# A change to a kernel

A Trainium2 kernel in Tile. Each change is traced through the code before it is run; then its result is given, and at the end why.

## The inputs

From the reference program:

~~~python
D_MODEL = 2048
BATCH = 1
SEQ = 256
DEPTH = 1
D_RNN = 2048
N_RNN_BLOCKS = 8
RNN_BLOCK = D_RNN // N_RNN_BLOCKS
CONV_WIDTH = 4
LRU_C = 8.0
N_Q_HEADS = 32
N_KV_HEADS = 4
HEAD_DIM = 64
Q_GROUP = N_Q_HEADS // N_KV_HEADS
WINDOW = 128
ATTN_BLOCK = 128
ROPE_THETA = 10000.0
D_FF = 4 * D_MODEL
RMS_EPS = 1e-6
NEG_INF = -1e30
IN_SPLITS = (D_RNN, D_RNN, N_Q_HEADS * HEAD_DIM, N_KV_HEADS * HEAD_DIM, N_KV_HEADS * HEAD_DIM, D_MODEL, D_MODEL)
IN_OFFSETS = tuple(int(o) for o in np.cumsum(IN_SPLITS)[:-1])
D_IN = int(sum(IN_SPLITS))
Q_CHUNK = 128
A_CONFIGS = ((128, 1), (512, 4), (2048, 16))
N_A_GROUPS = len(A_CONFIGS)
A_HEADS_PER_GROUP = 4
A_HEADS = N_A_GROUPS * A_HEADS_PER_GROUP
A_BLOCK = 128
B_HEADS = 8
MOBA_BLOCK = 256
MOBA_TOPK = 3
C_KV_HEADS = 3
C_GROUP = 4
C_HEADS = C_KV_HEADS * C_GROUP
CMP_STRIDE = 16
CMP_LEN = 2 * CMP_STRIDE
CMP_HIDDEN = 128
SLC_BLOCK = 64
SLC_TOPN = 16
WIN = 512
FORCE_SCORE = 1e9
N_HEADS = A_HEADS + B_HEADS + C_HEADS
def setup_inputs(seed=0):
    out = dict(first_inputs(seed))
    for name, value in second_inputs(seed + 1).items():
        if name != "x":
            out[name + "_2"] = value
    return out
def setup_inputs(seed=0):
    import zlib
    import numpy as np
    out = dict(_drawn_inputs(seed))
    spreads = {}
    factors = {'b_rg_a': 8.0,
     'b_rg_x': 8.0,
     'attn_sinks': 3.353,
     'norm_attn_2': 4.933,
     'conv_b_2': 6.184,
     'norm_mlp_2': 5.65}
    for name, (base, spread) in spreads.items():
        noise = np.random.default_rng([zlib.crc32(name.encode()), seed]).standard_normal(out[name].shape)
        drawn = base * np.exp(spread * noise) if base else spread * noise
        out[name] = __import__('jax').numpy.asarray(drawn.astype(out[name].dtype))
    for name, factor in factors.items():
        out[name] = (out[name] * factor).astype(out[name].dtype)
    return out
~~~

## The kernel

This version passes the check below. Parts that the changes do not touch are left out, as marked.

~~~python
import math
from contextlib import ExitStack
import numpy as np
import concourse.bass as bass
import concourse.tile as tile
from concourse import mybir
from concourse.masks import make_identity
from concourse._compat import with_exitstack
F32 = mybir.dt.float32
F32R = mybir.dt.float32r
I32 = mybir.dt.int32
AF = mybir.ActivationFunctionType
ALU = mybir.AluOpType
PSUM = bass.MemoryType.PSUM
D, S, P, DH = 2048, 256, 128, 64
EPS = 1e-6
NEG = -1e30
BIG = 3.0e38
A_W, B_W = 2304, 1536
C_BASE = A_W + B_W
FF2 = 5632
A_CONFIGS = ((128, 1), (512, 4), (2048, 16))
FF2_PARTS = (6, 6, 5, 5)
GELU_C = math.sqrt(2.0 / math.pi)
PAIRED = ([(o, k) for k in range(5) for o in range(2)] + [(0, 5), (0, 6), (0, 7), (1, 5), (1, 6), (1, 7)])
MADE_AT = (0, 1, 2, 3, 4, 6, 7, 8)
PC = {}
_n = 0
for _name, _w in (("g_mix_pre", 16), ("g_mix_post", 16), ("g_mlp_pre", 16), ("g_mlp_post", 16),
                  ("g_attn2", 16), ("g_mlp2", 16), ("g_final", 16), ("conv_w", 64), ("conv_b", 16),
                  ("b_rg_a", 16), ("b_rg_x", 16), ("lam", 16), ("conv2_w", 264), ("conv2_b", 88),
                  ("inv_freq", 1), ("sgn", 1)):
    PC[_name] = _n
    _n += _w
NPC = _n
def q_heads(j):
    return (j, 8 + j) if j < 8 else (8 + j, 16 + j)
def ar(a, n):
    return np.arange(a, a + n)
def head_cols(base, heads):
    return np.concatenate([ar(base + h * DH, DH) for h in heads])
def make_plan():
    plan = []
    def group(key, src, cols, kps):
        for kp in kps:
            plan.append((src, [key], 2 * kp, cols))
    def tall(name, src, kts):
        blocks = [((name, m), kt) for m in range(12, 16) for kt in kts]
        for i in range(0, len(blocks), 8):
            plan.append((src, blocks[i:i + 8], None, None))
    def paired(g0, g1, src, cols0, cols1):
        for o, kp in PAIRED:
            group((g0, g1)[o], src, (cols0, cols1)[o], (kp,))
    paired(("yr", 0), ("yr", 1), "w_in", ar(2048, 512), ar(2560, 512))
    for g in range(2, 4):
        group(("yr", g), "w_in", ar(2048 + 512 * g, 512), range(8))
    def around_gates(key, cols, n):
        for kp in range(8):
            group(key, "w_in", cols, (kp,))
            if n >= 0 and kp in (1, 4):
                k = n + (kp == 4)
                plan.append((("w_rg", k), [("rg", k)], 0, ar(0, 512)))
    for g in range(4):
        group(("xr", g), "w_in", ar(512 * g, 512), range(8))
        cols = np.concatenate([head_cols(4096, q_heads(j)) for j in range(4 * g, 4 * g + 4)])
        around_gates(("q", g), cols, 2 * g - 2)
    around_gates(("kv", 0), ar(6144, 512), 6)
    for g in range(4):
        group(("gr", g), "w_in", ar(6656 + 512 * g, 512), range(8))
        group(("pr", g), "w_rnn_proj", ar(512 * g, 512), range(8))
    for g in range(4):
        group(("ga", g), "w_in", ar(8704 + 512 * g, 512), range(8))
        group(("pa", g), "w_attn_proj", ar(512 * g, 512), range(8))
    for g in range(3):
        group(("wo", g), "w_out", ar(512 * g, 512), range(8))
    tall("wo", "w_out", range(16))
    for c in range(4):
        if c == 0:
            paired(("up", 0, 0), ("up", 0, 1), "w_mlp_up", ar(0, 512), ar(512, 512))
        for g in range(2 if c == 0 else 0, 4):
            group(("up", c, g), "w_mlp_up", ar(2048 * c + 512 * g, 512), range(8))
        for g in range(4 if c < 3 else 3):
            group(("dn", c, g), "w_mlp_down", ar(512 * g, 512), range(8 * c, 8 * c + 8))
    tall("dn", "w_mlp_down", range(48, 64))
    qc, kvc = C_BASE, C_BASE + 768
    def kv(i, h):
        return ar(kvc + i * 192 + h * DH, DH)
    c0 = np.concatenate([kv(0, 0), kv(0, 1), kv(0, 2), kv(1, 0), kv(1, 1), kv(1, 2), kv(2, 0), kv(4, 0)])
    c1 = np.concatenate([kv(2, 1), kv(4, 1), kv(2, 2), kv(4, 2), ar(qc, 256)])
    c2 = ar(qc + 256, 512)
    cv = np.concatenate([ar(kvc + 3 * 192, 192), ar(kvc + 5 * 192, 192), ar(kvc + 1152, 36)])
    paired(("c", 0), ("c", 1), "w_in_2", c0, c1)
    group(("c", 2), "w_in_2", c2, range(8))
    group(("cv", 0), "w_in_2", cv, range(8))
    for g in range(3):
        group(("a", g), "w_in_2", ar(768 * g, 512), range(8))
    av = np.concatenate([ar(768 * g + 512, 256) for g in range(3)])
    for g in range(2):
        group(("av", g), "w_in_2", av[384 * g:384 * g + 384], range(8))
    group(("b", 0), "w_in_2", ar(A_W, 512), range(8))
    group(("b", 1), "w_in_2", ar(A_W + 512, 512), range(8))
    group(("bv", 0), "w_in_2", ar(A_W + 1024, 512), range(8))
    for g in range(2):
        group(("wo2", g), "w_out_2", ar(512 * g, 512), (5, 6, 7, 0, 1, 2))
    for g in range(2):
        group(("wo2", g), "w_out_2", ar(512 * g, 512), (3, 4))
    for g in range(2, 4):
        group(("wo2", g), "w_out_2", ar(512 * g, 512), range(8))
    i0 = 0
    for c, n in enumerate(FF2_PARTS):
        for i in range(i0, i0 + n):
            group(("up2", i), "w_up_2", np.concatenate([ar(256 * i, 256), ar(FF2 + 256 * i, 256)]), range(8))
        e = i0 + n
        for g, kps in ((0, range(i0, e - 1)), (1, range(i0, e - 2)), (0, (e - 1,)), (1, (e - 2, e - 1)),
                       (2, range(i0, e)), (3, range(i0, e if c < 3 else i0))):
            group(("dn2", c, g), "w_down_2", ar(512 * g, 512), kps)
        i0 += n
    tall("dn2", "w_down_2", range(2 * (i0 - n), 2 * i0))
    return plan
PLAN = make_plan()
KIND = ["big" if c[3] is None or len(c[3]) == 512 else c[1][0][0] for c in PLAN]
NBIG = KIND.count("big")
SPLIT_AHEAD, RAW_BUFS = 4, 4
NHALF = 60
SLOT_NS = 2600.0
WARM = (9, 6, 6)
SIDE_NS = 500.0
BUDGET = 0.92
class Meter:
    def __init__(self, engine, fixed, rate):
        self.engine, self.fixed, self.rate, self.ns = engine, fixed, rate, 0.0
    def __getattr__(self, name):
        f = getattr(self.engine, name)
        def call(*args, **kw):
            out = kw.get("out", args[0] if args else None)
            n = 1
            for d in out.shape[1:]:
                n *= d
            self.ns += self.fixed + n * self.rate * (2 if name == "tensor_tensor_scan" else 1)
            return f(*args, **kw)
        return call
@with_exitstack
def two_block_kernel(ctx, tc, xT, pos, wbig, wcv, wav, par, sinks, tblT, onehot, tmask, mask1,
                     cmask, cw1, cw2, cpe, out):
    nc = tc.nc
    DVE, ACT, POOL, PE = nc.vector, nc.scalar, nc.gpsimd, nc.tensor
    DVE, ACT = Meter(DVE, 70.0, 1.05), Meter(ACT, 180.0, 0.84)
    const = ctx.enter_context(tc.tile_pool(name="const", bufs=1))
    ring = ctx.enter_context(tc.tile_pool(name="ring", bufs=1))
    halves = ctx.enter_context(tc.tile_pool(name="halves", bufs=NHALF))
    misc = ctx.enter_context(tc.tile_pool(name="misc", bufs=1))
    psum = ctx.enter_context(tc.tile_pool(name="psum", bufs=1, space=PSUM))
    dram = ctx.enter_context(tc.tile_pool(name="dram", bufs=1, space=bass.MemoryType.DRAM))
    ctx.enter_context(tc.manual_schedule())
    uid = [0]
    def nm(s):
        uid[0] += 1
        return f"{s}_{uid[0]}"
    def half(dt=F32, shape=(P, 2, S)):
        return halves.tile(list(shape), dt, tag="half", name=nm("half"))
    def mt(shape, tag, bufs=1, dt=F32):
        return misc.tile(shape, dt, tag=tag, bufs=bufs, name=nm(tag))
    def ps(tag, bufs):
        return psum.tile([P, 512], F32, tag=tag, bufs=bufs, name=nm(tag))
    def b2(ap):
        return ap[:, None, :].to_broadcast([P, 2, S])
    NS = len(PLAN)
    crit, pre, post, work = ([[] for _ in range(NS + 32)] for _ in range(4))
    first, last = {}, {}
    nmat = {}
    for i, (_, blocks, k0, _) in enumerate(PLAN):
        for bl in blocks:
            key = bl if k0 is not None else bl[0]
            first.setdefault(key, i)
            last[key] = i
            nmat[key] = nmat.get(key, 0) + (2 if k0 is not None else 1)
    tall_keys = {bl[0] for _, blocks, k0, _ in PLAN if k0 is None for bl in blocks}
    side, reuse, prev = {}, {}, None
    turns = ([], [])
    for _, blocks, k0, _ in PLAN:
        for bl in blocks:
            key = bl if k0 is not None else bl[0]
            if key not in side:
                side[key] = 1 - side[prev] if prev else 0
                turns[side[key]].extend([key] * (1 if key in tall_keys else 2))
            prev = key
    for turn in turns:
        for key, again in zip(turn, turn[2:] + [None] * 2):
            reuse.setdefault(key, first[again] if again else NS + 31)
    par_t = const.tile([P, NPC], F32, name="par_t")
    pos_i = half(I32, (P, S))
    snk = const.tile([P, 32], F32, name="snk")
    nsnk = const.tile([P, 32], F32, name="nsnk")
    msk1 = const.tile([P, S], F32, name="msk1")
    cmk = const.tile([P, 2, 2, 16], F32, name="cmk")
    ident = const.tile([P, P], F32, name="ident")
    identS = const.tile([P, P], F32, name="identS")
    ones = const.tile([P, 1], F32, name="ones")
    x3 = [mt([P, 3, S], "x3", 2) for _ in range(2)]
    CQ, SQ, CK = (x3[0][:, i, :] for i in range(3))
    SK, nz, rst = (x3[1][:, i, :] for i in range(3))
    hba = const.tile([P, 16], F32, name="hba")
    hbx = const.tile([P, 16], F32, name="hbx")
    c4 = const.tile([P, 16], F32, name="c4")
    nc4 = const.tile([P, 16], F32, name="nc4")
    halfpi = const.tile([P, 1], F32, name="halfpi")
    pads = [const.tile([P, 2, 260], F32, name=f"pad{i}") for i in range(2)]
    u_dram = dram.tile([32, 384], F32, name="u_dram")
    def col(name, i=0):
        c = PC[name] + i
        return par_t[:, c:c + 1]
    x_in = [half() for _ in range(8)]
    NG = PC["conv_w"]
    nc.scalar.dma_start(par_t[:, :NG], par[:, :NG])
    warm = const.tile([P, 1], F32, name="warm")
    DVE.memset(warm, 0.0)
    ACT.activation(warm, warm, AF.Copy)
    raws, highs, splits, srcs = {}, {}, {}, []
    cnt = {"big": 0, "cv": 0, "av": 0}
    for k, c in zip(KIND, PLAN):
        srcs.append((k, cnt[k], 512 if k == "big" else len(c[3])))
        cnt[k] += 1
    def halved(i):
        return (slice(0, 1), slice(1, 2)) if i == 0 else (slice(0, 2),)
    def issue_dma(i):
        if i >= NS:
            return
        k, n, w = srcs[i]
        t = ring.tile([P, 2, 512], F32, tag="raw", bufs=RAW_BUFS, name=nm("raw"))
        ap = {"big": wbig, "cv": wcv, "av": wav}[k][n]
        for a in halved(i):
            nc.sync.dma_start(t[:, a, :w], ap[:, a, :])
        raws[i] = t
    def issue_high(i):
        if i >= NS:
            return
        w = srcs[i][2]
        highs[i] = H = ring.tile([P, 2, 512], F32R, tag="wH", bufs=SPLIT_AHEAD + 1, name=nm("wH"))
        for a in halved(i):
            ACT.activation(H[:, a, :w], raws[i][:, a, :w], AF.Copy)
    def issue_low(i):
        if i >= NS:
            return
        w = srcs[i][2]
        t, H = raws.pop(i), highs.pop(i)
        L = ring.tile([P, 2, 512], F32R, tag="wL", bufs=SPLIT_AHEAD, name=nm("wL"))
        for a in halved(i):
            DVE.tensor_tensor(L[:, a, :w], t[:, a, :w], H[:, a, :w].bitcast(F32), op=ALU.subtract)
        splits[i] = (H, L)
        issue_dma(i + RAW_BUFS)
    for k in range(8):
        nc.sync.dma_start(x_in[k], xT[:, 2 * k:2 * k + 2, :])
        for i in range(2 * k, min(2 * k + 2, RAW_BUFS)):
            issue_dma(i)
    nhigh = nlow = 0
    POOL.memset(ones, 1.0)
    make_identity(nc, ident)
    DVE.tensor_scalar(identS, ident, 9.0 / 64.0, None, op0=ALU.mult)
    POOL.memset(halfpi, math.pi / 2)
    for t in pads:
        POOL.memset(t[:, :, 0:4], 0.0)
    def keep_warm(n):
        t = ps("sc", 2)
        for _ in range(n):
            PE.matmul(t[:, :P], ident, ident, start=True, stop=True)
    keep_warm(WARM[0])
    def split_act(src, H, L, scale=None):
        s = 1.0 if scale is None else scale
        ACT.activation(H, src, AF.Copy, scale=s)
        Hf = H.bitcast(F32)
        if scale is None:
            DVE.tensor_tensor(L, src, Hf, op=ALU.subtract)
        else:
            DVE.scalar_tensor_tensor(L, src, s, Hf, op0=ALU.mult, op1=ALU.subtract)
    class SumSq:
        def __init__(self):
            self.acc = None
            self.tail = []
        def add(self, src, tail=False):
            t = half(shape=src.shape)
            ACT.activation(t, src, AF.Square)
            if tail:
                self.tail.append(t)
            elif self.acc is None:
                self.acc = t
            elif len(src.shape) == 2:
                POOL.tensor_tensor(self.acc[:, 0, :], self.acc[:, 0, :], t, op=ALU.add)
            else:
                POOL.tensor_tensor(self.acc, self.acc, t, op=ALU.add)
        def fold(self):
            POOL.tensor_tensor(self.acc[:, 0, :], self.acc[:, 0, :], self.acc[:, 1, :], op=ALU.add)
        def stats(self):
            self.ps = ps("sc", 2)
            tiles = [self.acc[:, 0, :]] + self.tail
            for i, t in enumerate(tiles):
                for b in range(2):
                    PE.matmul(self.ps[:, b:b + 1], t[:, b * P:(b + 1) * P], ones, start=i == 0 and b == 0,
                              stop=i == len(tiles) - 1, skip_group_check=True)
        def rsqrt(self):
# ... lines 300 to 311 left out
        def bcast(self):
            self.pr = ps("sc", 2)
            for b in range(2):
                PE.matmul(self.pr[:, b * P:(b + 1) * P], self.y[:, b:b + 1].to_broadcast([P, P]), identS,
                          start=True, stop=True)
        def finish(self):
            self.R, self.rT = mt([P, S], "R", 2), mt([P, 2], "rT", 2)
            ACT.activation(self.R, self.pr[:, :S], AF.Copy)
            DVE.tensor_scalar(self.rT, self.y, 9.0 / 64.0, None, op0=ALU.mult)
    def norm_at(s, ss, after=None):
        pre[s].append(ss.fold)
        post[s].append(ss.stats)
        pre[s + 1].append(ss.rsqrt)
        post[s + 1].append(ss.bcast)
        pre[s + 2].insert(0, ss.finish)
        if after:
            pre[s + 2].insert(1, after)
    banks, rhs, done = {}, {}, {}
    moving = {"cv": 420, "av": 384, "bv": 512}
    def product(o, w, x, first_, last_):
        PE.matmul(o, w[0], x[0], start=first_, stop=False, skip_group_check=True)
        PE.matmul(o, w[0], x[1], start=False, stop=False, skip_group_check=True)
        PE.matmul(o, w[1], x[0], start=False, stop=last_, skip_group_check=True)
    def matmuls(i):
        _, blocks, k0, _ = PLAN[i]
        HL = splits.pop(i)
        for n, bl in enumerate(blocks if k0 is None else blocks * 2):
# ... lines 339 to 348 left out
            if k0 is None:
                w = [t.rearrange("p a b -> p (a b)")[:, n * P:(n + 1) * P] for t in HL]
                product(bk[0][:, :S], w, x, f, l)
                continue
            for m in range(0 if kind in moving else (2 if kind == "kv" else 4)):
                product(bk[m // 2][:, (m % 2) * S:(m % 2 + 1) * S], [t[:, n, m * P:(m + 1) * P] for t in HL], x,
                        f and m % 2 == 0, l)
            if kind == "kv" or kind in moving:
                for b in range(2):
                    if kind == "kv":
                        o, wc, st = bk[1][:, b * S:(b + 1) * S], slice(S, 512), f and b == 0
                    else:
                        o, wc, st = bk[b][:, :moving[kind]], slice(0, moving[kind]), f
                    product(o, [t[:, b * P:(b + 1) * P] for t in x], [t[:, n, wc] for t in HL], st, l)
    def on_evac(key, fn, at=None, need=NS + 31, table=None, rest=None):
        def run():
            for b, t in enumerate(banks.pop(key)):
                yield from fn(b, t)
            if rest:
                yield need
                for b in range(2):
                    yield from rest(b)
        s = last[key] + 1 if at is None else at
        if table:
            table[s].append(lambda: [None for _ in run()])
        else:
            work[s].append((min(need, reuse[key]), run))
    def on_work(s, need, run):
        work[s].append((need, run))
    queue = []
    def run_queue(due, until=0.0):
        queue.sort(key=lambda q: q[0])
        while queue and (queue[0][0] <= due or max(DVE.ns, ACT.ns) < until):
            need = next(queue[0][1], StopIteration)
            if need is StopIteration:
                queue.pop(0)
            elif need is not None:
                queue[0][0] = need
                queue.sort(key=lambda q: q[0])
    def view(t):
        return t.rearrange("p (a t) -> p a t", a=2)
# ... lines 390 to 392 left out
    def prod1(k):
        H, L = h1[k]
        for m in range(2):
            split_act(x_in[k][:, m, :], H[:, m, :], L[:, m, :], col("g_mix_pre", 2 * k + m))
        ss1.add(x_in[k])
    for k in range(8):
        crit[MADE_AT[k]].append(lambda k=k: prod1(k))
    def pick(lst):
        return lambda key, kt: (lst[kt // 2][0][:, kt % 2, :], lst[kt // 2][1][:, kt % 2, :])
    for kind in ("yr", "xr", "q", "kv", "gr", "ga"):
        rhs[kind] = pick(h1)
    def setup_pos():
# ... lines 405 to 471 left out
    def t5_build():
        oh = half(shape=(32, 384))
        tb = mt([32, 32], "t5b")
        mk = half(shape=(32, 384))
        nc.sync.dma_start(oh, onehot)
        nc.sync.dma_start(tb, tblT)
        nc.sync.dma_start(mk, tmask)
        return oh, tb, mk
    t5 = {}
    pre[10].append(lambda: t5.update(x=t5_build()))
    def t5_mm():
        oh, tb, mk = t5["x"]
        t5["ps"] = p = ps("sc", 2)
        PE.matmul(p[:32, :384], tb, oh, start=True, stop=True)
    def t5_out():
        oh, tb, mk = t5["x"]
        DVE.tensor_tensor(oh, t5["ps"][:32, :384], mk, op=ALU.add)
        POOL.dma_start(u_dram, oh)
    post[14].append(t5_mm)
    pre[15].append(t5_out)
    def bias_tile(h):
        t = half(shape=(P, S))
        nc.sync.dma_start(t, bass.AP(tensor=u_dram.tensor, offset=u_dram.offset + h * 384,
                                  ap=[[1, P], [1, S]]))
        return t
    gy = {}
    def load_small():
        nc.sync.dma_start(par_t[:, NG:], par[:, NG:])
        nc.sync.dma_start(pos_i, bass.AP(tensor=pos.tensor, offset=pos.offset, ap=[[0, P], [1, S]]))
        nc.sync.dma_start(snk, bass.AP(tensor=sinks.tensor, offset=sinks.offset, ap=[[0, P], [1, 32]]))
        nc.sync.dma_start(msk1, mask1)
        nc.sync.dma_start(cmk, cmask)
    pre[5].append(load_small)
    def gelu_steps(dst, t, tmp):
        ACT.activation(tmp, t, AF.Square)
        yield
        DVE.tensor_scalar(tmp, tmp, 0.044715, 1.0, op0=ALU.mult, op1=ALU.add)
        DVE.tensor_tensor(tmp, tmp, t, op=ALU.mult)
        yield
        ACT.activation(tmp, tmp, AF.Tanh, scale=GELU_C)
        yield
        DVE.scalar_tensor_tensor(dst, tmp, 1.0, t, op0=ALU.add, op1=ALU.mult)
        yield
    def gelu_into(dst, t, tmp):
        for _ in gelu_steps(dst, t, tmp):
            pass
    def ev_yr(g):
        def fn(b, t):
            gy[2 * g + b] = z = half()
            DVE.tensor_tensor(z, view(t), b2(ss1.R), op=ALU.mult)
            yield
        def rest(b):
            z = gy[2 * g + b]
            yield from gelu_steps(z, z, half())
        return fn, rest
# ... lines 527 to 530 left out
    def ev_xr(g):
        def fn(b, t):
            DVE.tensor_tensor(pads[b][:, :, 4:260], view(t), b2(ss1.R), op=ALU.mult)
            yield
        def rest(b):
# ... lines 536 to 546 left out
            H, L = half(F32R), half(F32R)
# ... lines 548 to 556 left out
    def ev_rg(n):
        st = {}
        def fn(b, t):
            th = half()
            bias = hbx if b else hba
            for m in range(2):
                f = 2 * n + m
                ACT.activation(th[:, m, :], view(t)[:, m, :], AF.Tanh, bias=bias[:, f:f + 1], scale=0.5)
                yield
            st[b] = th
            if b == 1:
                xfs.pop(n)
        def lru1():
            a, v = half(), half()
            for m in range(2):
# ... lines 572 to 575 left out
                yield
            sq = st.pop(0)
            ACT.activation(sq, a, AF.Square)
            yield
# ... lines 580 to 583 left out
            yield
            DVE.scalar_tensor_tensor(st[1], st[1], 1.0, xf.pop(n), op0=ALU.add, op1=ALU.mult)
            st["a"], st["v"] = a, v
            yield
        def lru2():
# ... lines 589 to 591 left out
            for m in range(2):
                DVE.tensor_tensor_scan(v[:, m, :], a[:, m, :], ix[:, m, :], 0.0, op0=ALU.mult, op1=ALU.add)
                yield
            g = gy.pop(n)
            DVE.scalar_tensor_tensor(g, v, 0.5, g, op0=ALU.mult, op1=ALU.mult)
            yield
            H, L = half(F32R), half(F32R)
# ... lines 599 to 603 left out
    def lru_pair(n):
        for k in (n, n + 1):
            yield from lru[k][1]()
        for k in (n, n + 1):
            v = lru[k][3]["v"]
            ACT.activation(v, v, AF.Sqrt, scale=0.25)
        yield
        for k in (n, n + 1):
            yield from lru[k][2]()
    for n in range(8):
        lru[n] = ev_rg(n)
        on_evac(("rg", n), lru[n][0], need=last["rg", n] + 2)
        if n % 2:
            on_work(last["rg", n] + 2, min(last["rg", n] + 16, first["pr", 0] + n - 2), lambda n=n: lru_pair(n - 1))
    rhs["pr"] = lambda key, kt: (yrnn[kt // 2][0][:, kt % 2, :], yrnn[kt // 2][1][:, kt % 2, :])
    qT, kT, vA = {}, {}, {}
    def rope(dst, n, t, C, Sn):
        zs, t1 = half(), half()
        z = view(t)
        for q in range(4):
            a, b = 32 * q, 32 * (q ^ 1)
            ACT.activation(zs[a:a + 32], z[b:b + 32], AF.Copy)
            yield
        DVE.tensor_tensor(t1, z, b2(C), op=ALU.mult)
        yield
        DVE.tensor_tensor(zs, zs, b2(Sn), op=ALU.mult)
        yield
        POOL.tensor_tensor(t1, t1, zs, op=ALU.add)
        dst[n] = t1
    def ev_q(g):
        def fn(b, t):
            yield from rope(qT, 2 * g + b, t, CQ, SQ)
        return fn
    for g in range(4):
        on_evac(("q", g), ev_q(g))
    def ev_kv(b, t):
        if b == 0:
            yield from rope(kT, 0, t, CK, SK)
        else:
            vA[0] = v = half()
            for i in range(2):
                DVE.tensor_scalar(v[:, i, :], view(t)[:, i, :], ss1.rT[:, i:i + 1], None, op0=ALU.mult)
                yield
    on_evac(("kv", 0), ev_kv, need=last["kv", 0] + 2)
    def stack(t, o):
        r, n = slice(64 * o, 64 * o + 64), slice(64 - 64 * o, 128 - 64 * o)
        q = half(F32R)
        ACT.activation(q[r], t[r], AF.Copy)
        DVE.tensor_tensor(q[n], t[r], q[r].bitcast(F32), op=ALU.subtract)
        return q
    class Unit:
        def __init__(self, qk, v0, v1, base, T, sink=None, gate=None):
            self.qk, self.v, self.b = qk, (v0, v1), base
            self.T, self.sink, self.gate = T, sink, gate
        def scores(self):
            self.sc = ps("sc", 2)
            qk = self.qk()
            for b in range(2):
                for n, (q, k) in enumerate(qk):
                    PE.matmul(self.sc[:, b * S:(b + 1) * S], q[:, b * P:(b + 1) * P], k, start=n == 0,
                              stop=n == len(qk) - 1, skip_group_check=True)
        def exp(self):
            self.p = half(shape=(P, 388))
            nmx = mt([P, 2], "nmx", 8)
            self.den = mt([P, 2], "den", 8)
            T, p, o = self.T(), self.p, 1
            init = BIG
            if self.sink is not None:
                o = 0
                init = self.sink
                DVE.tensor_copy(p[:, 0:130:129], self.sink.to_broadcast([P, 2]))
            DVE.tensor_tensor_reduce(out=p[:, 1:129], in0=self.sc[:, 0:128], in1=T[:, 127::-1], scale=-1.0,
                                     scalar=init, op0=ALU.add, op1=ALU.min, accum_out=nmx[:, 0:1])
            DVE.tensor_tensor_reduce(out=p[:, 130:386], in0=self.sc[:, S:2 * S], in1=T[:, ::-1], scale=-1.0,
                                     scalar=init, op0=ALU.add, op1=ALU.min, accum_out=nmx[:, 1:2])
            ACT.activation(p[:, o:129], p[:, o:129], AF.Exp, bias=nmx[:, 0:1], scale=-1.0,
                           accum_out=self.den[:, 0:1])
            ACT.activation(p[:, 129 + o:386], p[:, 129 + o:386], AF.Exp, bias=nmx[:, 1:2], scale=-1.0,
                           accum_out=self.den[:, 1:2])
            self.nmx = nmx
        def scale(self, rc=None):
            if rc is None:
                rc = mt([P, 2], "rc", 4)
                DVE.reciprocal(rc, self.den)
                if self.gate is not None:
                    DVE.tensor_tensor(rc, rc, self.gate(), op=ALU.mult)
            p = self.p
            DVE.tensor_scalar(p[:, 1:129], p[:, 1:129], rc[:, 0:1], None, op0=ALU.mult)
            DVE.tensor_scalar(p[:, 130:386], p[:, 130:386], rc[:, 1:2], None, op0=ALU.mult)
        def tr(self):
            self.pt = ps("pt", 1)
            for i, c in enumerate((1, 130, 258)):
                PE.transpose(self.pt[:, i * P:(i + 1) * P], self.p[:, c:c + P], ident)
        def evpt(self):
            self.PT = half(shape=(P, 384))
            ACT.activation(self.PT, self.pt[:, :384], AF.Copy)
        def pv(self, ot, start=True, stop=True):
            r = slice(self.b, self.b + DH)
            v0, v1 = self.v
            PE.matmul(ot[r, 0:256], v0(), self.PT[:, 0:256], start=start, stop=False, skip_group_check=True)
            PE.matmul(ot[r, 128:256], v1(), self.PT[:, 256:384], start=False, stop=stop, skip_group_check=True)
    def duo(s, u0, u1, before=None, ot=None, start=True, stop=True, extra=None, done=None):
        box = ot if ot is not None else {}
        def pv():
            if start:
                box["ot"] = ps("ot", 1)
            for u in (u0, u1):
                u.pv(box["ot"], start, stop and extra is None)
            if extra:
                extra(box["ot"])
        if before:
            pre[s].append(before)
        post[s].append(u0.scores)
        pre[s + 1].append(u0.exp)
        post[s + 1].append(u1.scores)
        pre[s + 2] += [u1.exp, u0.scale]
        post[s + 2].append(u0.tr)
        pre[s + 3] += [u0.evpt, u1.scale]
        post[s + 3].append(u1.tr)
        pre[s + 4].append(u1.evpt)
        post[s + 4].append(pv)
        if done:
            pre[s + 5].append(lambda: done(box["ot"]))
    def store_split(dst, key, slot):
        def fn(ot):
            if key not in dst:
                dst[key] = (half(F32R), half(F32R))
            H, L = dst[key]
            split_act(ot[:, 0:S], H[:, slot, :], L[:, slot, :])
        return fn
    yatt = {}
    sa = first["gr", 0] + 12
    qs1, ks1 = {}, {}
    def pair(q, qm, ks, km, o):
        r = slice(64 * o, 64 * o + 64)
        q = q[:, qm, :]
        return (q, ks[o][:, km, :]), (q[r], ks["L"][r, km, :])
    def qk1(j, o):
        return pair(qs1[j // 2, o], j % 2, ks1, j // 8, o)
    def stack_q1(n):
        t = qT.pop(n)
        for o in range(2):
            qs1[n, o] = stack(t, o)
            yield
    def stack_k1():
        yield from stack_k(ks1, kT.pop(0))
    def stack_k(dst, t):
        L = dst["L"] = half(F32R)
        for o in range(2):
            r, n = slice(64 * o, 64 * o + 64), slice(64 - 64 * o, 128 - 64 * o)
            H = dst[o] = half(F32R)
            ACT.activation(H[r], t[r], AF.Copy)
            yield
            ACT.activation(H[n], t[r], AF.Copy)
            DVE.tensor_tensor(L[r], t[r], H[r].bitcast(F32), op=ALU.subtract)
            yield
    on_work(last["kv", 0] + 2, sa - 1, stack_k1)
    for n in range(8):
        on_work(sa + 8 * n - 8, sa + 8 * n - 1, lambda n=n: stack_q1(n))
    for j in range(16):
        hA, hB = q_heads(j)
        us = []
        for i, h in enumerate((hA, hB)):
            kvh = h // 8
            us.append(Unit(lambda j=j, i=i: qk1(j, i),
                           lambda kvh=kvh: vA[0][:, 0, kvh * DH:(kvh + 1) * DH],
                           lambda kvh=kvh: vA[0][:, 1, kvh * DH:(kvh + 1) * DH],
                           64 * i, lambda: msk1, sink=nsnk[:, h:h + 1]))
        duo(sa + 4 * j, us[0], us[1], done=store_split(yatt, j // 2, j % 2))
    rhs["pa"] = lambda key, kt: (yatt[kt // 2][0][:, kt % 2, :], yatt[kt // 2][1][:, kt % 2, :])
    sg, rr, mix = {}, {}, {}
    def ev_gate(g):
        def fn(b, t):
            z = half()
            DVE.tensor_tensor(z, view(t), b2(ss1.R), op=ALU.mult)
            yield
            ACT.activation(z, z, AF.Tanh, scale=0.5)
            sg[b] = z
            yield
        return fn
    def ev_pr(g):
        def fn(b, t):
            z = sg.pop(b)
            DVE.scalar_tensor_tensor(z, z, 1.0, view(t), op0=ALU.add, op1=ALU.mult)
            rr[2 * g + b] = z
            yield
        return fn
    def ev_pa(g):
        def fn(b, t):
            z = sg.pop(b)
            DVE.scalar_tensor_tensor(z, z, 1.0, view(t), op0=ALU.add, op1=ALU.mult)
            POOL.tensor_tensor(z, z, rr.pop(2 * g + b), op=ALU.add)
            yield
            H, L = half(F32R), half(F32R)
            split_act(z, H, L, 0.5)
            mix[2 * g + b] = (H, L)
            yield
        return fn
    for g in range(4):
        on_evac(("gr", g), ev_gate(g))
        on_evac(("pr", g), ev_pr(g))
        on_evac(("ga", g), ev_gate(g))
        on_evac(("pa", g), ev_pa(g), need=first["wo", 0] + 2 * g)
    rhs["wo"] = lambda key, kt: (mix[kt // 2][0][:, kt % 2, :], mix[kt // 2][1][:, kt % 2, :])
    xres = {}
    def load_x():
        for k in range(8):
            xres[k] = half()
            nc.sync.dma_start(xres[k], xT[:, 2 * k:2 * k + 2, :])
    pre[first["wo", 0] + 2].append(load_x)
    def scaled(ss, src, dst, gain, f, tail=False):
        ss.add(src, tail)
        if len(src.shape) == 2:
            src, dst = src[:, None, :], dst[:, None, :]
        for m in range(src.shape[1]):
            if tail:
                DVE.tensor_scalar(dst[:, m, :], src[:, m, :], col(gain, f + m), None, op0=ALU.mult)
            else:
                yield
                ACT.activation(dst[:, m, :], src[:, m, :], AF.Copy, scale=col(gain, f + m))
        yield
    def post_norm(ss, ys, resid, gnext, ssn, hn, s1):
        def crit_norm():
            ss.stats()
            keep_warm(WARM[1])
            ss.rsqrt()
            ss.bcast()
            keep_warm(WARM[2])
        crit[s1].append(crit_norm)
        def total(k, m=slice(0, 2)):
            y, r = ys[k], ss.pr[:, :S]
            DVE.tensor_tensor(y[:, m, :], y[:, m, :], b2(r) if k else r, op=ALU.mult)
            eng = DVE if k < 2 else POOL
            eng.tensor_tensor(resid[k][:, m, :], resid[k][:, m, :], y[:, m, :], op=ALU.add)
        def prod(k):
            H, L = hn[k] = half(F32R), half(F32R)
            for m in range(2):
                if k == 0:
                    total(k, m)
                split_act(resid[k][:, m, :], H[:, m, :], L[:, m, :], col(gnext, 2 * k + m))
            ys.pop(k)
            if k == 0:
                total(1)
            ssn.add(resid[k])
        for k in range(8):
            if k > 1:
                crit[s1 + MADE_AT[k - 1]].append(lambda k=k: total(k))
            crit[s1 + MADE_AT[k]].append(lambda k=k: prod(k))
    ywo = {}
    ssw = SumSq()
    def ev_wo(g):
        def fn(b, t):
            y = ywo[2 * g + b] = half()
            yield from scaled(ssw, view(t), y, "g_mix_post", 4 * g + 2 * b)
        return fn
    def ev_wo_t(m):
        def fn(b, t):
            if m % 2 == 0:
                ywo[m // 2] = half()
            yield from scaled(ssw, t[:, :S], ywo[m // 2][:, m % 2, :], "g_mix_post", m, m == 15)
            if m == 14:
                ssw.fold()
        return fn
    for g in range(3):
        on_evac(("wo", g), ev_wo(g))
    for m in range(12, 16):
        on_evac(("wo", m), ev_wo_t(m), table=crit if m == 15 else None, need=last["wo", m] + 2)
    ss2 = SumSq()
    h2 = {}
    s1 = first["up", 0, 0]
    post_norm(ssw, ywo, xres, "g_mlp_pre", ss2, h2, s1)
    norm_at(s1 + 11, ss2)
    rhs["up"] = lambda key, kt: (h2[kt // 2][0][:, kt % 2, :], h2[kt // 2][1][:, kt % 2, :])
    ub = {}
    def ev_up(c, g):
        def fn(b, t):
            z = half()
            DVE.scalar_tensor_tensor(z, view(t), 0.0, b2(ss2.R), op0=ALU.max, op1=ALU.mult)
            yield
            H, L = half(F32R), half(F32R)
            ACT.activation(H, z, AF.Square)
            DVE.tensor_tensor(z, z, z, op=ALU.mult)
            yield
            DVE.tensor_tensor(L, z, H.bitcast(F32), op=ALU.subtract)
            ub[c, 2 * g + b] = (H, L)
            yield
        return fn
    for c in range(4):
        for g in range(4):
            on_evac(("up", c, g), ev_up(c, g), need=first["dn", c, 0] + 2 * g - 1)
    rhs["dn"] = lambda key, kt: tuple(ub[kt // 16, kt % 16 // 2][i][:, kt % 2, :] for i in range(2))
    ymlp = {}
    ssm = SumSq()
    def ev_dn(c, g):
        def fn(b, t):
            n = 2 * g + b
            if c == 0:
                ymlp[n] = half()
                ACT.activation(ymlp[n], view(t), AF.Copy)
            else:
                DVE.tensor_tensor(ymlp[n], ymlp[n], view(t), op=ALU.add)
            if c == 3:
                yield from scaled(ssm, ymlp[n], ymlp[n], "g_mlp_post", 2 * n)
            yield
        return fn
    def ev_dn_t(m):
        def fn(b, t):
            y = ymlp[m // 2][:, m % 2, :]
            DVE.tensor_tensor(y, y, t[:, :S], op=ALU.add)
            yield from scaled(ssm, y, y, "g_mlp_post", m, m == 15)
            if m == 14:
                ssm.fold()
        return fn
    for c in range(4):
        for g in range(4 if c < 3 else 3):
            on_evac(("dn", c, g), ev_dn(c, g))
    for m in range(12, 16):
        on_evac(("dn", m), ev_dn_t(m), table=crit if m == 15 else None, need=last["dn", m] + 2)
    ss3 = SumSq()
    h3 = {}
    s2 = first["c", 0]
    post_norm(ssm, ymlp, xres, "g_attn2", ss3, h3, s2)
    RQ = const.tile([P, S], F32, name="RQ")
    rT3h = const.tile([P, 2], F32, name="rT3h")
    def after3():
        DVE.tensor_scalar(RQ, ss3.R, 0.125, None, op0=ALU.mult)
        DVE.tensor_scalar(rT3h, ss3.rT, 0.5, None, op0=ALU.mult)
    norm_at(s2 + 11, ss3, after3)
    for kind in ("c", "cv", "a", "av", "b", "bv"):
        rhs[kind] = lambda key, kt: (h3[kt // 2][0][:, kt % 2, :], h3[kt // 2][1][:, kt % 2, :])
    XC = [None, None]
    w1t = [None, None]
    w2t = {}
    def load_cmp():
        for i in range(2):
            XC[i] = mt([P, 3, S], "x3", 2)
            w1t[i] = [half(shape=(P, 4, P)) for _ in range(4)]
            for q in range(4):
                nc.sync.dma_start(w1t[i][q], cw1[i, :, 4 * q:4 * q + 4, :])
            POOL.memset(XC[i][:, 1:3, 240:256], 0.0)
            nc.sync.dma_start(XC[i][:, 0, 240:256], cpe[i])
        w2t[0] = mt([P, 2, DH], "w2k")
        w2t[1] = mt([P, DH], "w2v")
        for r in range(2):
            nc.sync.dma_start(w2t[0][:, r, :], cw2[0])
        nc.sync.dma_start(w2t[1], cw2[1])
    pre[s2 + 1].append(load_cmp)
    kC, qC, vC, gC = {}, {}, {}, {}
    def ev_x(i, h, z, base):
        DVE.tensor_tensor(XC[i][0:64, h, 0:240], z[base:base + 64, 0:240], ss3.R[0:64, 0:240], op=ALU.mult)
        DVE.tensor_tensor(XC[i][64:128, h, 0:240], z[base:base + 64, 16:256], ss3.R[64:128, 16:256], op=ALU.mult)
    def ev_sw(i, z):
        t = kC[i] = half()
        for br in range(2):
            for o in (0, 64):
                DVE.tensor_tensor(t[o:o + 64, br, :], z[64 * br:64 * br + 64, :], ss3.R[o:o + 64, :], op=ALU.mult)
                yield
    def ev_qs(dst, n, t, R):
        dst[n] = half()
        DVE.tensor_tensor(dst[n], view(t), b2(R), op=ALU.mult)
    def ev_c0(b, t):
        z = view(t)
        if b == 0:
            for a in ((0, 0, z[:, 0, :], 0), (0, 1, z[:, 0, :], 64), (0, 2, z[:, 1, :], 0),
                      (1, 0, z[:, 1, :], 64)):
# ... lines 969 to 976 left out
    def ev_c1(b, t):
        if b == 0:
            yield from ev_sw(1, view(t)[:, 0, :])
            yield from ev_sw(2, view(t)[:, 1, :])
        else:
            yield ev_qs(qC, 0, t, RQ)
    def ev_c2(b, t):
        yield ev_qs(qC, 1 + b, t, RQ)
    def ev_cv(b, t):
        if b == 0:
            gC[0] = mt([P, 2, 36], "gC")
        vC[b] = half(shape=(P, 384))
        ACT.activation(vC[b], t[:, 0:384], AF.Copy, scale=ss3.rT[:, b:b + 1])
        ACT.activation(gC[0][:, b, :], t[:, 384:420], AF.Tanh, scale=rT3h[:, b:b + 1])
        if b == 1:
            DVE.tensor_scalar(gC[0], gC[0], 0.5, 0.5, op0=ALU.mult, op1=ALU.add)
        yield
# ... lines 994 to 998 left out
    def cmp_hidden(i):
        p = cmp["h", i] = ps("sc", 2)
        for l in range(16):
            PE.matmul(p[:, 0:48].rearrange("p (h n) -> p h n", h=3), w1t[i][l // 4][:, l % 4, :],
                      XC[i][:, :, l:l + 241:16], start=l == 0, stop=l == 15)
    def cmp_gelu(i):
        p = cmp.pop(("h", i))
        bias = mt([P, 1], "cb", 2)
        DVE.tensor_copy(bias, p[:, 15:16])
# ... lines 1008 to 1021 left out
    def cmp_kv_mm():
        p = cmp["kv"] = ps("sc", 2)
        PE.matmul(p[:, 0:48], w2t[0].rearrange("p a d -> p (a d)"), cmp["hk"].rearrange("p h n -> p (h n)"),
                  start=True, stop=True)
        for h in range(3):
            PE.matmul(p[:, 64 + 64 * h:128 + 64 * h], cmp["hv"][:, h].rearrange("p a n -> p (a n)"), w2t[1],
                      start=True, stop=True)
    def cmp_kv_ev():
        kc, vc = mt([P, 3, 2, 16], "kc"), mt([P, 3, DH], "vc")
        DVE.memset(kc, 0.0)
        k = cmp["kv"][:, 0:48].rearrange("p (h n) -> p h n", h=3)
        for o in range(2):
            DVE.tensor_copy(kc[64 * o:64 * o + 64, :, o, :], k[64 * o:64 * o + 64])
        DVE.tensor_copy(vc, cmp["kv"][:, 64:256].rearrange("p (h d) -> p h d", h=3))
        cmp["k"], cmp["v"] = kc, vc
    def cmp_scores():
        p = cmp["s"] = ps("sc", 2)
        for qb in range(2):
            for j in range(6):
                c = (qb * 6 + j) * 32
                PE.matmul(p[:, c:c + 32], qC[j // 2][:, j % 2, qb * P:(qb + 1) * P],
                          cmp["k"][:, j // 2].rearrange("p a n -> p (a n)"), start=True, stop=True)
# ... lines 1044 to 1072 left out
    def cmp_tr(kvh):
        p = cmp["t", kvh] = ps("sc", 2)
        for qb in range(2):
            PE.transpose(p[:, qb * P:(qb + 1) * P],
                         cmp["p"][qb][:, 4 * kvh:4 * kvh + 4, :].rearrange("p h n -> p (h n)"), ident)
    def cmp_tr_ev(kvh):
        t = half(shape=(P, S))
        ACT.activation(t, cmp.pop(("t", kvh))[:, :S], AF.Copy)
        cmp["pT", kvh] = t
    b = last["c", 0] + 3
# ... lines 1083 to 1096 left out
    def stack_c(n):
        t, q = kC.pop(n), qC.pop(n)
        H, L = ksC[n] = half(F32R), half(F32R)
        split_act(t, H, L)
        yield
        for o in range(2):
            qsC[n, o] = stack(q, o)
            yield
# ... lines 1105 to 1119 left out
            def fetch(bt=bt, i=i):
                for o in range(2):
                    bt[o] = bias_tile(20 + 2 * i + o)
            def extra(ot, i=i):
                for o in range(2):
                    h = 2 * i + o
                    r, kr = slice(64 * o, 64 * o + 64), slice(32 * (h % 4), 32 * (h % 4) + 32)
                    PE.matmul(ot[r, 0:S], cmp["v"][kr, h // 4, :], cmp["pT", h // 4][kr, :],
                              start=False, stop=True, skip_group_check=True,
                              tile_position=(32 * (h % 4), 64 * o))
# ... lines 1130 to 1135 left out
    def ev_a(g):
        def fn(b, t):
            yield ev_qs((qA, kA)[b], g, t, (RQ, ss3.R)[b])
        return fn
    def ev_av(g):
        def fn(b, t):
            vAm[b, g] = half(shape=(P, 384))
            ACT.activation(vAm[b, g], t[:, 0:384], AF.Copy, scale=ss3.rT[:, b:b + 1])
            yield
        return fn
# ... lines 1146 to 1150 left out
    def stack_qk(qs, ks, q, k, n):
        t = q.pop(n)
        for o in range(2):
            qs[n, o] = stack(t, o)
            yield
        ks[n] = {}
        yield from stack_k(ks[n], k.pop(n))
    def qkA(g, jp, o):
        return pair(qsA[g, o], jp, ksA[g], jp, o)
# ... lines 1160 to 1168 left out
        def fetch(o, g):
            bt[o, g] = bias_tile(4 * g + 2 * jp + o)
# ... lines 1171 to 1200 left out
            def pv(u0=u0, u1=u1, box=box):
                box["ot"] = ps("ot", 1)
                u0.pv(box["ot"])
                u1.pv(box["ot"])
# ... lines 1205 to 1217 left out
    def ev_b(i):
        def fn(b, t):
            yield ev_qs((qB, kB)[i], b, t, (RQ, ss3.R)[i])
        return fn
    def ev_bv(b, t):
        vB[b] = half(shape=(P, 512))
        ACT.activation(vB[b], t, AF.Copy, scale=ss3.rT[:, b:b + 1])
        yield
# ... lines 1226 to 1228 left out
    def qkB(i, o):
        return pair(qsB[i // 2, o], i % 2, ksB[i // 2], i % 2, o)
# ... lines 1231 to 1240 left out
        def fetch(bt=bt, i=i):
            for o in range(2):
                bt[o] = bias_tile(12 + 2 * i + o)
# ... lines 1244 to 1248 left out
    def ev_wo2(g):
        def fn(b, t):
            n = 2 * g + b
            DVE.tensor_tensor(xres[n], xres[n], view(t), op=ALU.add)
            yield
            H, L = half(F32R), half(F32R)
            for m in range(2):
                split_act(xres[n][:, m, :], H[:, m, :], L[:, m, :], col("g_mlp2", 2 * n + m))
                yield
            h4[n] = (H, L)
            ss4.add(xres[n])
            yield
# ... lines 1261 to 1267 left out
    def ev_up2(i):
        st = {}
        def fn(b, t):
            DVE.tensor_tensor(pads[b][:, :, 4:260], view(t), b2(ss4.R), op=ALU.mult)
            yield
        def rest(b):
# ... lines 1274 to 1284 left out
            if b == 1:
# ... lines 1286 to 1289 left out
                H, L = half(F32R), half(F32R)
# ... lines 1291 to 1294 left out
    for i in range(22):
# ... lines 1296 to 1298 left out
        fn, rest = ev_up2(i)
        on_evac(("up2", i), fn, at=None if i else s3 + 9, rest=rest,
                need=min(need - 1, last["up2", min(i + 1, 21)] if i < 21 else NS))
    rhs["dn2"] = lambda key, kt: (f2[kt // 2][0][:, kt % 2, :], f2[kt // 2][1][:, kt % 2, :])
    ssf = SumSq()
    xg = {}
    def ev_dn2(c, g):
        def fn(b, t):
            n = 2 * g + b
            DVE.tensor_tensor(xres[n], xres[n], view(t), op=ALU.add)
            if c == 3:
                xg[n] = half()
                yield from scaled(ssf, xres[n], xg[n], "g_final", 2 * n)
            yield
        return fn
    def ev_dn2_t(m):
        def fn(b, t):
            x = xres[m // 2][:, m % 2, :]
            if m % 2 == 0:
                xg[m // 2] = half()
            DVE.tensor_tensor(x, x, t[:, :S], op=ALU.add)
            yield from scaled(ssf, x, xg[m // 2][:, m % 2, :], "g_final", m, m == 15)
            if m == 14:
                ssf.fold()
        return fn
# ... lines 1324 to 1328 left out
    def ahead(i):
        return min(SPLIT_AHEAD, i // 2)
# ... lines 1331 to 1363 left out
    for k in range(8):
        for m in (slice(0, 1), slice(1, 2)) if k == 0 else (slice(0, 2),):
            y = xg[k][:, m, :]
            DVE.tensor_tensor(y, y, ssf.pr[:, None, :S].to_broadcast(list(y.shape)), op=ALU.mult)
            (nc.sync if k % 2 else nc.scalar).dma_start(out[:, 2 * k + m.start:2 * k + m.stop, :], y)
def _bucket():
    n = np.arange(0, 256)
    nf = np.maximum(n, 1).astype(np.float32)
    large = 16 + (np.log(nf / np.float32(16)) / np.float32(math.log(2048 / 16)) * np.float32(16)).astype(np.int32)
    return np.where(n < 16, n, np.minimum(large, 31))
# ... lines 1374 to 1397 left out
def _feat(a):
    return np.asarray(a, np.float32).reshape(-1, 128).T
def _arrange(inp):
    A = {k: np.asarray(v) for k, v in inp.items()}
    rows = np.concatenate([head_cols(0, q_heads(j)) for j in range(16)])
    W = {
        "w_in": A["w_in"][0], "w_rnn_proj": A["w_rnn_proj"][0], "w_attn_proj": A["w_attn_proj"][0][rows],
        "w_out": A["w_out"][0], "w_mlp_up": A["w_mlp_up"][0], "w_mlp_down": A["w_mlp_down"][0],
        "w_in_2": A["w_in_2"][0], "w_out_2": A["w_out_2"][0], "w_up_2": A["w_up_2"][0],
# ... lines 1407 to 1413 left out
    cnt = {"big": 0, "cv": 0, "av": 0}
    for k, (src, blocks, k0, cols) in zip(KIND, PLAN):
        if k0 is None:
            for n, ((_, m), kt) in enumerate(blocks):
# ... lines 1418 to 1421 left out
        blk = W[src][k0 * 128:(k0 + 2) * 128]
        c0 = int(cols[0])
        if (np.diff(cols) == 1).all():
            blk = blk[:, c0:c0 + len(cols)]
        else:
            blk = blk[:, cols]
        {"big": wbig, "cv": wcv, "av": wav}[k][cnt[k]] = blk.reshape(2, 128, -1).transpose(1, 0, 2)
        cnt[k] += 1
    par = np.zeros((128, NPC), np.float32)
    def put(name, a):
        f = _feat(a)
        par[:, PC[name]:PC[name] + f.shape[1]] = f
# ... lines 1434 to 1448 left out
    par[:, PC["inv_freq"]] = np.tile(freq, 4)
    par[:, PC["sgn"]] = np.tile(np.repeat(np.array([-1.0, 1.0], np.float32), 32), 2)
# ... lines 1451 to 1463 left out
def kernel(**inputs):
# ... lines 1465 to 1468 left out
    for name, a in _arrange(inputs).items():
        arrays[f"in_{name}_dram"] = a
        args.append(nc.dram_tensor(f"in_{name}_dram", a.shape, mybir.dt.from_np(a.dtype), kind="ExternalInput").ap())
    args.append(nc.dram_tensor("out_0_dram", (128, 16, 256), F32, kind="ExternalOutput").ap())
# ... lines 1473 to 1478 left out
~~~

## The check

Each version is built for the chip and then run in the instruction-level simulator with its race detector on. The run must end, and the outputs must be finite and agree with the reference within bounds. A version can fail by a data race, a semaphore race, a deadlock, NaN or inf, wrong values, a read of memory that it has not written, or a refusal by the build. The simulator fills memory that was never written with NaN and refuses most reads of bytes that still belong to an earlier tile. Tile gives a tile its slot at its first write; tiles of one tag take their slots in the order in which the code first writes them, while other ready work may be reordered; a deadlock over slots is found when the kernel is built.

## Change 1, to the kernel above

~~~diff
--- before.py
+++ after.py
@@ -54,20 +54,22 @@
     paired(("yr", 0), ("yr", 1), "w_in", ar(2048, 512), ar(2560, 512))
     for g in range(2, 4):
         group(("yr", g), "w_in", ar(2048 + 512 * g, 512), range(8))
-    def around_gates(key, cols, n):
+    def around_gates(key, cols, n, at=(1, 4)):
         for kp in range(8):
             group(key, "w_in", cols, (kp,))
-            if n >= 0 and kp in (1, 4):
-                k = n + (kp == 4)
+            if n >= 0 and kp in at:
+                k = n + at.index(kp)
                 plan.append((("w_rg", k), [("rg", k)], 0, ar(0, 512)))
     for g in range(4):
         group(("xr", g), "w_in", ar(512 * g, 512), range(8))
         cols = np.concatenate([head_cols(4096, q_heads(j)) for j in range(4 * g, 4 * g + 4)])
         around_gates(("q", g), cols, 2 * g - 2)
-    around_gates(("kv", 0), ar(6144, 512), 6)
-    for g in range(4):
-        group(("gr", g), "w_in", ar(6656 + 512 * g, 512), range(8))
-        group(("pr", g), "w_rnn_proj", ar(512 * g, 512), range(8))
+    around_gates(("kv", 0), ar(6144, 512), 6, (3, 6))
+    for gs in ((0, 1), (2, 3)):
+        for g in gs:
+            group(("gr", g), "w_in", ar(6656 + 512 * g, 512), range(8))
+        for g in gs:
+            group(("pr", g), "w_rnn_proj", ar(512 * g, 512), range(8))
     for g in range(4):
         group(("ga", g), "w_in", ar(8704 + 512 * g, 512), range(8))
         group(("pa", g), "w_attn_proj", ar(512 * g, 512), range(8))
@@ -778,19 +780,19 @@
             DVE.tensor_tensor(z, view(t), b2(ss1.R), op=ALU.mult)
             yield
             ACT.activation(z, z, AF.Tanh, scale=0.5)
-            sg[b] = z
+            sg[2 * g + b] = z
             yield
         return fn
     def ev_pr(g):
         def fn(b, t):
-            z = sg.pop(b)
+            z = sg.pop(2 * g + b)
             DVE.scalar_tensor_tensor(z, z, 1.0, view(t), op0=ALU.add, op1=ALU.mult)
             rr[2 * g + b] = z
             yield
         return fn
     def ev_pa(g):
         def fn(b, t):
-            z = sg.pop(b)
+            z = sg.pop(2 * g + b)
             DVE.scalar_tensor_tensor(z, z, 1.0, view(t), op0=ALU.add, op1=ALU.mult)
             POOL.tensor_tensor(z, z, rr.pop(2 * g + b), op=ALU.add)
             yield
~~~

### Trace

1. The diff, in order.
 - `around_gates` gains `at=(1, 4)`, and `kp == 4` becomes `at.index(kp)`. This fixes where the `("rg", k)` chunks sit in PLAN.
 - The kv call passes `(3, 6)`, so rg 6 and rg 7 move within kv's ten chunks.
 - The gr/pr order becomes gr0 gr1 pr0 pr1 gr2 gr3 pr2 pr3. This moves PLAN indices, `first`, `last`, `side` and `reuse`, the accumulator banks, and the lifetimes of the tag "half" tiles.
 - `sg` is keyed by `2 * g + b` in `ev_gate`, `ev_pr` and `ev_pa`.

2. Rg positions, with kv's first chunk as step 0. Before: kp0, kp1, rg6 at 2, kp2-4, rg7 at 6, kp5-7, gr0 at 10. After: kp0-3, rg6 at 4, kp4-6 at 5-7, rg7 at 8, kp7 at 9, gr0 at 10. `at.index(3)` is 0 and `at.index(6)` is 1, so k = 6 and 7. For the q groups `at.index(1)` and `at.index(4)` give the old values. The host packs from the same PLAN, so chunk data and consumer agree.

3. Does gr0 take rg7's banks too early? Sides alternate against `prev`, so rg6, rg7 and gr0 share the side opposite kv. `reuse[rg6]` = 8 with `need=last+2` = 6. `reuse[rg7]` = 10 and `need` = 10, entered at `last + 1` = 9. `reuse` is by definition `first[again]`, the step at which an evacuation falls due, so a need equal to it is the ordinary contract. The step loop itself is left out. The kv evacuation enters at 10 and its bank is next wanted by gr1 at 18, where pr0 stood before.

4. New keys in `sg`. gr0 writes 0 and 1, gr1 writes 2 and 3, then pr0 pops 0 and 1 and pr1 pops 2 and 3. With the old key `b`, gr1 would have overwritten gr0; the new key closes that. ga g and pa g use the same 2g+b, and the pr pops have emptied those keys first. By `reuse`, gr0 (10-17) is due at pr0 (26) and gr1 (18-25) at pr1 (34), both before the pr evacuations enter at 34 and 42.

5. Is `yrnn` ready for pr0? `lru_pair(6)` enters at rg7+2 = 10 and is due at min(8+16, 26+7-2) = 24. pr0 now starts at 26. The pairs are complete before they are read.

6. Lifetimes of "half" tiles, where `NHALF = 60`. gr g's evacuation allocates two (`z = half()`), and these live as sg, then in place as rr, until `ev_pa`. Old sg+rr totals: 2 from 18, 4 from 34, 6 from 50, 8 from 66. New: 2 from 18, 4 from 26, 6 from 50, 8 from 58. The new order therefore holds two more during 26-34 and 58-66. `yrnn` still has 16 tiles until pr3, which stays at 66-73 and releases a pair per chunk from 66.

7. Window 26-34, middle trip: h1 16, yrnn 16, sg 4, k stacks 3, vA 1, yatt 2, q side about 10 or 11, units 2. That is about 55, so this window fits. At 22-24 the later lru due date overlaps the first unit: h1 16, yrnn 12, gy 2, q 10, k and v 4, sg 2, lru temporaries 6 to 10 and units 1 or 2 stay within 60.

8. Window 58-66. `sa` = 10+12 = 22, unchanged, so duo j starts at 22+4j.
 - h1: 16, until ga3.
 - yrnn: 16, until chunk 66.
 - yatt: `store_split` allocates two at 27+8n, so 10 after step 59.
 - ks1 3 and vA 1: 4.
 - q: `stack_q1(6)` enters at sa+40 = 62. Until then qT[6], qT[7] and the two qs1[5] tiles make 4. qs1[4] goes after `u1.scores` of j=9 at 59, and qs1[5] not before 67.
 - sg+rr: 8 once gr3 is evacuated. That enters at 58 and is due at `reuse` = pr3 = 66.
 The sum is 58 before any unit tile.

9. Unit tiles for j=10, s=62: p0 from 63, p1 from 64. p0 is released by `u0.tr` at the end of 64. With `stack_q1(6)` untouched the count is 59 at 63 and 60 at 64. Its first tile gives 61 at 64, and its second makes 62 until qT[6] goes, then 61.

10. Does the old order meet the same excess? There gr3 ends at 65, so sg+rr is 6 here. The same moment is 56+2 = 58, and 60 with both stack tiles. It just fits. At 66 the gr3 tiles arrive as pr3 begins releasing yrnn pairs.

11. Is the excess only a delay? Suppose the stack's first tile is emitted at 62 or 63. At 64 the lists run `[u1.exp, u0.scale]`: `u1.exp` first writes p1, the 61st tile, so the DVE must wait for a slot. The nearest release is p0's, by `u0.tr` on PE, but that transpose needs `u0.scale`, emitted on the same DVE behind the blocked write. The kernel's `tc.manual_schedule()` keeps the instructions of each engine in the order written, so the later scale cannot pass. The yrnn release by chunk 66 lies behind `u0.tr` on PE, whose instructions `tc.manual_schedule()` keeps in the order written too. The waits close a cycle.

12. Will the stack be emitted that early? `run_queue` also runs undue work while `max(DVE.ns, ACT.ns) < until`. Per step the split costs about 1145 ns on DVE and 1040 ns on ACT, and a duo adds roughly 600 to 700 ns. Against `SLOT_NS` 2600 times `BUDGET` 0.92 this leaves some 500 ns a step, if `until` is built that way (the loop is left out). gr3's evacuation, about 1200 ns per engine and earlier in need, would be done near 61, leaving 62-65 for the stack, due only at 69. Were it held back past 66, the released yrnn pairs would make room, so this point rests on the pacing.

13. Weighing. Renamed keys, bank reuse, rg placement and lru deadlines all close. What stays open is the half pool: two gate tiles live eight steps earlier, against sixteen yrnn tiles that go no sooner, bring the demand to 61 or 62 of 60 slots around step 64. The forecast is a deadlock over slots found at the build; the unseen pacing loop is the main doubt.

Verdict before the run: it deadlocks (chance of passing: 36 in 100).

### Result

The version deadlocked.

~~~text
DeadlockException: Deadlock detected!
Tile half_923_6477 (needed by I-6480, InstTensorCopy from kernel.py::142) is waiting for a slot of tag 'half' of pool 'halves' (bufs=60); all of that tag's slots are held by half_17_141, half_18_142, half_19_143, half_20_144, half_21_145, half_22_146, half_23_147, half_24_148, half_25_149, half_26_150, half_27_151, half_28_152, half_29_153, half_30_154, half_31_155, half_32_156, half_359_2748, half_360_2749, half_372_2850, half_373_2851, half_451_3458, half_452_3459, half_459_3524, half_460_3525, half_506_3830, half_544_4149, half_550_4186, half_551_4187, half_552_4194, half_553_4195, half_565 [cut]
Tile raw_928_6491 (needed by I-6492, InstDMACopy from kernel.py::234) is waiting for a slot of tag 'raw' of pool 'ring' (bufs=4); all of that tag's slots are held by raw_899_6312, raw_905_6352, raw_910_6388, raw_920_6444.
If the tiles on a line above must be live at the same time, raise bufs= for their tag or give some of them another tag.
  line 1475, in kernel: with tile.TileContext(nc) as tc:
~~~

## Trying a fix

Steps 9 to 11 found it: `half_923_6477`, first written by an `InstTensorCopy`, fits the sink copy in `u1.exp` at step 64, waiting on all 60 `half` slots (list cut). `raw_928_6491` likely waits behind it. The repair tried here keeps `stack_q1(6)` out until `pr3` releases `yrnn` at 66.

~~~diff
--- before.py
+++ after.py
@@ -762,5 +762,5 @@
     on_work(last["kv", 0] + 2, sa - 1, stack_k1)
     for n in range(8):
-        on_work(sa + 8 * n - 8, sa + 8 * n - 1, lambda n=n: stack_q1(n))
+        on_work(sa + 8 * n - 4, sa + 8 * n - 1, lambda n=n: stack_q1(n))
     for j in range(16):
         hA, hB = q_heads(j)
~~~

`stack_q1(6)` now enters at 66 instead of 62, still due at 69 before its first scores at 70. Without its net extra tile, step 64 holds 58 plus `p0` and `p1`, exactly 60. From 66 `pr3` and `pv` release slots for the stack. The fit has no slack, so one tile missed in a left-out line, or shifted work near steps 22 or 58, could deadlock again. A pass is somewhat more likely than not. Chance of passing: 66 in 100.

The patched version passed the check.

The pass confirms that holding back the query stack is enough to end the deadlock over `half` slots. It does not confirm step 64 or the exact count of 60, which rest partly on left-out lines, as does the raw tile's wait. The patch cures the fault for the check (not run on a chip) and keeps the whole change. It gives up four steps of early start for every `stack_q1(n)`, not only n = 6.

## Why change 1 failed

A tile of a shared tag needs a free slot at its first write, and under `tc.manual_schedule()` an engine that waits for one holds back everything queued behind it. The slot rule comes from the check's description and the message, and the fixed order on VectorE from the kernel's `tc.manual_schedule()`.

Before the change, gr3's two tiles arrived only as pr3 began to release `yrnn`, so the gates held 6 slots around step 64 and the peak, by the trace's count, was 60. The early stack was affordable there.

On a chip. The build stops while the instructions are being ordered, so no program exists and nothing reaches a chip.

The trace in hindsight. The forecast was right, by the real cause. Steps 8, 9 and 11 decided it, and they hold. Among the printed lines, only the first write of `p` in `Unit.exp` fits the blocked instruction; the held ids do not prove step 64.

Step 12 rested on the left-out pacing loop and guessed `until`. The patched version's pass, with only the stack's entry moved, supports its view that the stack was emitted early, without showing the step. Step 3 leaned on the same unseen loop, and the pass supports it too, since the patched version keeps the new rg positions and bank order.

To carry over. When a reorder makes results live earlier in a shared-tag pool, sum the live tiles at each later step, including work that may be pulled forward, and check whether the release that a blocked write needs depends on work queued behind that write, directly or through another engine.
